# A change to a kernel

A Trainium2 kernel in raw Bass. Each change is traced through the code before it is run; then its result is given, and at the end why.

## The inputs

From the reference program:

~~~python
D_MODEL = 1024
BATCH = 1
SEQ = 1024
DEPTH = 2
N_EVEN = (DEPTH + 1) // 2
N_ODD = DEPTH // 2
DN_ALPHA = (2.0 * DEPTH) ** 0.25
DN_BETA = (8.0 * DEPTH) ** -0.25
RNN_WIDTH = D_MODEL // 2
RNN_HEADS = 8
RNN_HEAD_DIM = RNN_WIDTH // RNN_HEADS
CONV_WIDTH = 4
RG_C = 8.0
MLA_HEADS = 8
MLA_NOPE = 64
MLA_ROPE = 32
MLA_V = 64
MLA_Q_RANK = D_MODEL // 4
MLA_KV_RANK = D_MODEL // 8
MLA_WIDTH = MLA_HEADS * MLA_V
ROPE_THETA = 10000.0
Q_BLOCK = 128
AB_WIDTH = RNN_WIDTH + MLA_WIDTH
AB_IN = RNN_WIDTH + AB_WIDTH + MLA_Q_RANK + MLA_KV_RANK + MLA_ROPE
SSD_INNER = 2 * D_MODEL
SSD_HEAD_DIM = 64
SSD_HEADS = SSD_INNER // SSD_HEAD_DIM
SSD_GROUPS = 4
SSD_STATE = 128
SSD_CHUNK = 128
SSD_CONV_DIM = SSD_INNER + 2 * SSD_GROUPS * SSD_STATE
SSD_IN = SSD_INNER + SSD_CONV_DIM + SSD_HEADS
DEPTH_2 = 1
MIX_WIDTH = D_MODEL
ATTN_WIDTH = MIX_WIDTH // 2
SSM_WIDTH = MIX_WIDTH - ATTN_WIDTH
HEAD_DIM = 64
N_HEADS = ATTN_WIDTH // HEAD_DIM
BLOCK = 128
SSM_GROUP = 16
D_FF = 2816
def setup_inputs(seed=0):
    out = dict(first_inputs(seed))
    for name, value in second_inputs(seed + 1).items():
        if name != "x":
            out[name + "_2"] = value
    return out
def setup_inputs(seed=0):
    import zlib
    import numpy as np
    out = dict(_drawn_inputs(seed))
    spreads = {}
    factors = {'ab_conv_b': 2.693,
     'ab_gate_a_b': 8.0,
     'ab_gate_x_b': 8.0,
     'mla_q_norm': 8.0,
     'mla_kv_norm': 8.0,
     'ssd_conv_b': 4.148,
     'a_re_2': 200.0,
     'b_glu_2': 23.167,
     'ffn2_post_g_2': 3.542,
     'a_im_2': 33.296,
     'log_dt_2': 37.944,
     'b_re_2': 45.32,
     'b_im_2': 46.936,
     'c_re_2': 45.472,
     'c_im_2': 46.256}
    for name, (base, spread) in spreads.items():
        noise = np.random.default_rng([zlib.crc32(name.encode()), seed]).standard_normal(out[name].shape)
        drawn = base * np.exp(spread * noise) if base else spread * noise
        out[name] = __import__('jax').numpy.asarray(drawn.astype(out[name].dtype))
    for name, factor in factors.items():
        out[name] = (out[name] * factor).astype(out[name].dtype)
    return out
~~~

## The kernel

This version passes the check below. Parts that the changes do not touch are left out, as marked.

~~~python
import math
from contextlib import ExitStack
import numpy as np
import concourse.bass as bass
from concourse import mybir
F32 = mybir.dt.float32
F32R = mybir.dt.float32r
I32 = mybir.dt.int32
ALU = mybir.AluOpType
ACT = mybir.ActivationFunctionType
P = 128
SEQ = 1024
# ... lines 13 to 29 left out
ATT_HEADS, HD = 8, 64
NEG = -1.0e30
S5_GROUPS, S5_STATE, S5_CH = 32, 64, 16
S5_T = 8
S5_N = SEQ // S5_T
S5_Q = S5_GROUPS // 2
B_IN = 0
B_OUT = B_IN + 16
B_DT = B_OUT + KT
B_SSD = B_DT + 1
SSD_BLOCKS = 18
B_FFN1 = B_SSD + SSD_GROUPS * SSD_BLOCKS
SSD_AHEAD = 3
def _ssd_order():
    order = [(0, "in", j) for j in range(SSD_AHEAD)]
    for g in range(SSD_GROUPS):
        order += [(g, "in", j) for j in range(SSD_AHEAD, 6)]
        order += [(g, "z", j) for j in range(4)]
        if g + 1 < SSD_GROUPS:
            order += [(g + 1, "in", j) for j in range(SSD_AHEAD)]
        order += [(g, "out", m) for m in range(KT)]
    return {what: B_SSD + n for n, what in enumerate(order)}
SSD_AT = _ssd_order()
SSD_OUT = frozenset(b for (_, kind, _), b in SSD_AT.items() if kind == "out")
FFN_HEAD = 4
FFN_QUADS = (FT - FFN_HEAD) // 2
FFN_BLOCKS = 4 * FFN_HEAD + KT * (len(FFN_PARTS) + 1)
MIX_HEAD = 6
B_MIX = B_FFN1 + FFN_BLOCKS
B_GLU = B_MIX + 16 + MIX_HEAD
B_MIXOUT = B_GLU + 4
B_FFN2 = B_MIXOUT + 2 * KT
B_END = B_FFN2 + FFN_BLOCKS
VEC = {}
def _vec_layout():
    at = 0
    for name, n in (("conv_w", 16), ("conv_b", 4), ("ga_b", 4), ("gx_b", 4), ("lam", 4), ("qn", 2), ("kvn", 1),
                    ("ln1_g", 8), ("ln1_b", 8), ("ssd", SSD_GROUPS * 34), ("ln2_g", 8), ("ln2_b", 8),
                    ("f1_pre", 8), ("f1_post", 8), ("m_pre", 8), ("m_post", 8), ("f2_pre", 8), ("f2_post", 8),
                    ("dsk", 4), ("bglu", 4), ("dtb", 32), ("alog", 32), ("ssd_d", 32)):
        VEC[name] = (at, n)
        at += n
    return at
VEC_COLS = _vec_layout()
class Steps:
    def __init__(self, eng, sem):
        self.eng, self.sem, self.n, self.i, self.per = eng, sem, 0, None, 0
    def __call__(self, ins):
        self.n += 1
        ins.then_inc(self.sem, 1)
        return self.n
    def wait(self, mark=None):
        k = self.n if mark is None else mark
        self.eng.wait_ge(self.sem, k if self.i is None else k + self.i * self.per)
    def link(self, ins):
        self(ins)
        self.wait()
    def enter(self, i, per):
        self.i, self.per, self.start = i, per, self.n
    def leave(self, turns):
        assert self.n - self.start == self.per, (self.n - self.start, self.per)
        self.n, self.i = self.start + turns * self.per, None
def build(nc, ins, out):
    ctx = ExitStack()
    with ctx:
        _build(nc, ctx, ins, out)
def _build(nc, ctx, ins, out):
    sems = {}
    def sem(name):
        if name not in sems:
            sems[name] = ctx.enter_context(nc.semaphore(name))
        return sems[name]
    base = 16512
    def at(name, kib, shape, dt=F32):
        return nc.alloc_sbuf_tensor_at(name, shape, dt, offset=base + int(kib * 1024))
    WS = at("WS", 0, [P, 2, 1024])
    WH = at("WH", 8, [P, 2, 1024], F32R)
    WL = at("WL", 16, [P, 2, 1024], F32R)
    IDENT = at("IDENT", 24, [P, P])
    ONES = at("ONES", 24.5, [P, P])
# ... lines 110 to 115 stand in the diff
    EDX = at("EDX", 29.75, [P, TT, SSD_HEADS])
    CDEC = at("CDEC", 30.75, [P, TT, SSD_HEADS])
    ACC = at("ACC", 32, [P, KT, SEQ])
    XH = at("XH", 64, [P, KT, SEQ], F32R)
    XL = at("XL", 96, [P, KT, SEQ], F32R)
    HH = at("HH", 128, [P, KT, SEQ], F32R)
    HL = at("HL", 160, [P, KT, SEQ], F32R)
    T = [at(f"T{k}", 192 + 4 * k, [P, SEQ]) for k in range(3)]
    DTT = at("DTT", 204, [P, TT, SSD_HEADS])
    ADT = at("ADT", 205, [P, TT, SSD_HEADS])
    ECS = at("ECS", 206, [P, TT, SSD_HEADS])
    XIN = at("XIN", 128, [P, TT, D])
    G = at("G", 128, [P, KT, SEQ])
    Y = at("Y", 160, [P, KT, SEQ])
    RGR, RGI, RGAA = (at(n, 32 + 8 * k, [P, 2, SEQ]) for k, n in enumerate(("RGR", "RGI", "RGAA")))
    RGSQ = at("RGSQ", 56, [P, SEQ])
    BD = at("BD", 60, [P, 2, 4, P])
    LB = [at(f"LB{k}", 152 + 4 * k, [P, SEQ]) for k in range(2)]
    POSI = at("POSI", 200, [P, SEQ], I32)
    QT = [at(f"QT{k}", 64 - 32 * k, [P, 2, SEQ]) for k in range(2)]
    KTT = [at(f"KTT{k}", 72 - 32 * k, [P, 2, SEQ]) for k in range(2)]
    RTMP = at("RTMP", 48, [P, 2, SEQ])
    VTOK = at("VTOK", 80, [P, TT, 512])
    PP = at("PP", 96, [P, 2, SEQ])
    PODD = at("PODD", 120, [P, SEQ])
    PT = [at(f"PT{k}", 104 + 8 * k, [P, 2, SEQ]) for k in range(2)]
    SEL, SELD = at("SEL", 124, [16, TT, P]), at("SELD", 60, [16, TT, P])
    ROWS = at("ROWS", 206.5, [16, P])
    SUMS = at("SUMS", 29.5, [P, 32])
    YFIRST = at("YFIRST", 29.75, [P, HALF])
    WUQ = at("WUQ", 204, [P, 2, 2, P])
    WUKV = at("WUKV", 200, [P, 1024])
    WK = at("WK", 206, [P, 2, NOPE])
    COS = at("COS", 192, [P, SEQ])
    SIN = at("SIN", 196, [P, SEQ])
    BIAS = at("BIAS", 200, [P, SEQ])
    YGH = at("YGH", 176, [P, 4, SEQ], F32R)
    YGL = at("YGL", 144, [P, 4, SEQ], F32R)
    XST = at("XST", 128, [P, 4, SEQ])
    SYT = at("SYT", 128, [P, TT, GW])
    BT = at("BT", 144, [P, SEQ])
    CT = at("CT", 148, [P, SEQ])
    BTOK = at("BTOK", 152, [P, TT, P])
    PREV = at("PREV", 156, [P, GW])
    YOS = at("YOS", 158, [P, GW])
    ZT = at("ZT", 160, [P, 4, SEQ])
    XTOK = at("XTOK", 176, [P, TT, GW])
    DEC = [at(f"DEC{k}", 192 + 4 * k, [P, HPG, P]) for k in range(2)]
    XDD = [at(f"XDD{k}", 200 + 2 * k, [P, GW]) for k in range(2)]
    DTE_, DTS_, DTQ = (at(f"DTX{k}", 192 + k, [P, TT * SSD_HEADS]) for k in range(3))
    CSROW = at("CSROW", 195, [P, 2, P])
    DTR = at("DTR", 196, [P, SEQ])
    NCS = at("NCS", 205, [P, TT, SSD_HEADS])
    MQ = at("MQ", 128, [P, 4, SEQ])
    MK = at("MK", 144, [P, 4, SEQ])
    MV = at("MV", 160, [P, TT, 512])
    MU = at("MU", 176, [P, 4, SEQ])
    DIST = at("DIST", 192, [P, SEQ])
    LOGC = at("LOGC", 196, [P, SEQ])
    DBIAS = at("DBIAS", 64, [P, 4, SEQ])
    UG = at("UG", 64, [P, S5_GROUPS, P])
    GP = at("GP", 80, [P, 2, S5_Q, P])
    TOE = at("TOE", 80, [P, S5_GROUPS, P])
    GIN = at("GIN", 96, [P, S5_Q, 2, P])
    RMT = at("RMT", 192, [P, S5_Q, S5_N])
    TMP = at("TMP", 154, [P, S5_Q // 2, S5_N])
    CA = at("CA", 128, [P, 2, S5_Q, S5_T + 1, S5_CH])
    RE = at("RE", 8, [P, S5_Q, S5_N])
    RI = at("RI", 16, [P, S5_Q, S5_N])
    REH, RIH = (at(n, 192 + 4 * k, [P, S5_Q // 2, S5_N]) for k, n in enumerate(("REH", "RIH")))
    RTH = at("RTH", 200, [P, S5_Q // 2, S5_N // 2])
    CAB = [at(f"CAB{k}", 180 + 4.5 * k, [P, 2, 4, S5_T + 1, S5_CH]) for k in range(2)]
    GPM = at("GPM", 32, [P, 2, S5_Q, P])
    SR = at("SR", 146, [P, S5_Q // 2, S5_N])
    SI = at("SI", 150, [P, S5_Q // 2, S5_N])
    K0S = at("K0S", 160, [16, S5_GROUPS, P])
    VR = at("VR", 48, [P, S5_Q, S5_N])
    VI = at("VI", 56, [P, S5_Q, S5_N])
    CTMP = at("CTMP", 189, [P, 4, S5_T + 1, S5_CH])
    GTMP = at("GTMP", 61, [P, 4, S5_T, S5_CH])
# ... lines 196 to 272 left out
    def half(h):
        return slice(0, SEQ) if h is None else slice(h * HALF, (h + 1) * HALF)
# ... lines 275 to 313 left out
    def norm_rows(pe, name, i=None, bufs=T):
        turn, sq0, kts = NORM[name]
        d_sq = 0 if i is None else i * kts
        for k in range(kts):
            pe.wait_ge(SQ, sq0 + k + 1 + d_sq)
            for h in range(2):
                last = nc.tensor.matmul(PA[:, h * HALF:(h + 1) * HALF], ONES[:], bufs[k % 2][:, h * HALF:(h + 1) * HALF],
# ... lines 321 to 326 left out
    def const_pool(pool, st):
# ... lines 328 to 330 left out
        st(ms(ONES[:], 1.0))
# ... lines 332 to 339 left out
        st(sel(out=GT[:], in_=ONES[:], compare_op=ALU.is_gt, fill=0.0, base=0, pattern=[[-1, P]], channel_multiplier=1))
        st(sel(out=LE[:], in_=ONES[:], compare_op=ALU.is_ge, fill=0.0, base=0, pattern=[[1, P]], channel_multiplier=-1))
# ... lines 342 to 496 left out
    def rope_tensor(pe):
# ... lines 498 to 500 left out
        nc.tensor.matmul(PB[:, 0:1], SM[0:1, 0:P], ONES[0:1, 0:1], start=True, stop=True)
        nc.tensor.matmul(PB[:, 1:2], SM[0:1, P:2 * P], ONES[0:1, 0:1], start=True, stop=True).then_inc(ROPE_F, 1)
# ... lines 503 to 920 left out
    def project(pe, i, c):
        bank, order = chunk_bank(i, c), chunk_order(i)
# ... lines 923 to 934 left out
        if c < 4:
            pe.wait_ge(WQL[c // 2], 64 * i + 64)
            for kt in range(2):
                last = nc.tensor.matmul(bank, WUQ[:, c // 2, kt], Y[:, 4 + kt, h], start=(kt == 0), stop=(kt == 1))
        else:
            for s in range(2):
                pe.wait_ge(WQL[s], 64 * i + 64)
            last = nc.tensor.matmul(bank, WK[:].rearrange("p s c -> p (s c)"), Y[:, 6, h], start=True, stop=True)
        last.then_inc(QKP, 1)
    def project_scalar(act, i, c):
        bank, h, t = chunk_bank(i, c), half(c % 2), (i + 1) % 2
        act.wait_ge(QKP, 6 * i + chunk_order(i).index(c) + 1)
        if c < 4:
            nc.scalar.activation(QT[t][0:NOPE, c // 2, h], bank[0:NOPE], ACT.Copy)
            nc.scalar.activation(RTMP[RR, c // 2, h], bank[RS_], ACT.Copy).then_inc(QKC, 1)
        else:
            nc.scalar.activation(KTT[t][0:NOPE, 0, h], bank[0:NOPE], ACT.Copy)
            nc.scalar.activation(KTT[t][0:NOPE, 1, h], bank[NOPE:P], ACT.Copy).then_inc(QKC, 1)
    def project_vector(dve, st, i, c):
# ... lines 954 to 956 left out
        bank, h, t, s = chunk_bank(i, c), half(c % 2), (i + 1) % 2, c // 2
        dve.wait_ge(QKC, 6 * i + chunk_order(i).index(c) + 1)
        st(tt(QT[t][RR, s, h], bank[RR], COS[RR, h], ALU.mult))
# ... lines 960 to 971 left out
    def mla_beside_scalar(act, v):
        for _, i, c in mla_chunks(v):
            project_scalar(act, i, c)
    def mla_between(dve, st, v):
        if v < 4 * TT:
            for _, i, c in mla_chunks(v):
# ... lines 978 to 1101 left out
    def ln_tensor(pe, turn, name):
        sq0 = NORM[name][1]
        pe.wait_ge(LN_VECTOR, LN_TURN * turn + MSUM + 1)
        for h in range(2):
            nc.tensor.matmul(PB[:, half(h)], ONES[:], T[2][:, half(h)], start=True, stop=True).then_inc(MROW, 1)
        for h in range(2):
            for k in range(KT):
                pe.wait_ge(SQ, sq0 + KT * h + k + 1)
                nc.tensor.matmul(PA[:, half(h)], ONES[:], SQB[:, k, half(h)], start=(k == 0), stop=(k == KT - 1)).then_inc(SUMMED, 1)
# ... lines 1111 to 1155 left out
    def dt_tensor(pe, part):
# ... lines 1157 to 1175 left out
        else:
# ... lines 1177 to 1180 left out
            nc.tensor.matmul(PB[:, 0:N_DT], ONES[:], adt, start=True, stop=True)
# ... lines 1182 to 1563 left out
    def post_rows(pe, u, h):
        pe.wait_ge(P_SUM, 14 * (u - 1) + 7 * h + 7)
        nc.tensor.matmul(PA[:, half(h)], ONES[:], RPS[u][:, h], start=True, stop=True).then_inc(P_ROWS, 1)
# ... lines 1567 to 1610 left out
    def pre_rows(pe, u, h):
        pe.wait_ge(Q_SUM, 14 * u + 7 * h + 7)
        nc.tensor.matmul(PB[:, half(h)], ONES[:], RPRE[:, half(h)], start=True, stop=True).then_inc(Q_ROWS, 1)
# ... lines 1614 to 1754 left out
    QUAD_OF = {A11: "B11", S2: "T2", S1: "T1", S3: "T3", A12: "B21", A22: "T4", S4: "B22"}
    BANKS = ((PS[0][:, LO_H], PS[0][:, HI_H], PS[1][:, LO_H]), (PS[1][:, HI_H], PA[:, LO_H], PA[:, HI_H]))
    BANK_OF = {A11: 0, S2: 1, S1: 2, S3: 1, A12: 0, A22: 1, S4: 2}
# ... lines 1758 to 1762 left out
    class Rows:
        def __init__(self, part, kind):
            self.part, self.kind = part, kind
        def __getitem__(self, at_):
            _, k, c = at_
# ... lines 1768 to 1848 left out
    def quads_tensor(pe, turn, b0):
        for b in (b0 + 4 * FFN_HEAD - 2, b0 + 4 * FFN_HEAD - 1):
            pe.wait_ge(PS_READ[b % 2], times(b))
        for n in range(QUADS):
            g, banks = QUADS * turn + n, BANKS[n % 2]
            for j in range(7):
# ... lines 1855 to 1867 left out
                hi, lo, bank = quad("hi", QUAD_OF[j]), quad("lo", QUAD_OF[j]), banks[BANK_OF[j]]
                for k in range(4):
                    for t, (w, x) in enumerate(((PH, hi), (PH, lo), (PL, hi))):
                        last = nc.tensor.matmul(bank, w[:, j, k * P:(k + 1) * P], x[:, k],
# ... lines 1872 to 2391 left out
    def u_loads(eng):
# ... lines 2393 to 2395 left out
        for j in range(S5_T):
            eng.dma_start(UG[16 * j:16 * j + 16], u[j]).then_inc(UGL, 16)
# ... lines 2398 to 2404 left out
    def y_stores(eng, k):
# ... lines 2406 to 2408 left out
        for j in range(S5_T):
            eng.dma_start(y[j][:, g], UG[16 * j:16 * j + 16, g]).then_inc(YD, 16)
# ... lines 2411 to 2429 left out
    def s5_rates(dve, st, n):
# ... lines 2431 to 2457 left out
        elif n == 2:
# ... lines 2459 to 2464 left out
            for _ in range(3):
# ... lines 2466 to 2513 left out
            L(tt(W3, W1, ARE, ALU.mult))
            L(tt(W4, wim, AIM, ALU.mult))
            L(tt(W3, W3, W4, ALU.add))
            L(tt(W3, W3, W2, ALU.mult))
            L(tt(W4, wim, ARE, ALU.mult))
            L(tt(W5, W1, AIM, ALU.mult))
            L(tt(W4, W4, W5, ALU.subtract))
            L(tt(W4, W4, W2, ALU.mult))
        elif part == 2:
            over_c = lambda t: t.unsqueeze(2).broadcast_to([P, S5_Q, S5_CH])
            cmul(st, (BB[:, 0], BB[:, 1]), (over_c(W3), over_c(W4)), (BR[:, 0], BR[:, 1]), BTMP[:])
        else:
            for k in range(2 * part - 4, min(2 * part - 2, S5_T + 1)):
                cmul(st, (PW[:, 0, k], PW[:, 1, k]), (PW[:, 0, k - 1], PW[:, 1, k - 1]), (PW[:, 0, 1], PW[:, 1, 1]), W1)
            if part == 6:
                for k in range(S5_T):
                    L(v.tensor_copy(RPW[:, :, k], PW[:, :, S5_T - 1 - k]))
                v.tensor_copy(EP[:, 3:4], EP[:, 0:1]).then_inc(SMALL_V, 1)
    def s5_vector(dve, st):
        v = nc.vector
        tt, stt, ts = v.tensor_tensor, v.scalar_tensor_tensor, v.tensor_scalar
        L = st.link
        L(v.tensor_copy(RMT[:], XX.unsqueeze(2).broadcast_to([P, S5_Q, S5_N])))
        L(v.memset(RMT[:, :, 0:1], 0.0))
        sr, si = SR[:].rearrange("p q n -> p (q n)"), SI[:].rearrange("p q n -> p (q n)")
        for h, (pr, pi) in enumerate(((PA, PB), (PS[0], PS[1]))):
            flat = lambda t: t[:, 8 * h:8 * h + 8].rearrange("p q n -> p (q n)")
            dve.wait_ge(S5_PRODUCTS, S5S + h + 1)
            L(tt(flat(VR), pr[:], flat(RE), ALU.mult))
            L(tt(sr, pi[:], flat(RI), ALU.mult))
            L(tt(flat(VR), flat(VR), sr, ALU.add))
            L(tt(flat(VI), pi[:], flat(RE), ALU.mult))
            tt(si, pr[:], flat(RI), ALU.mult).then_inc(S5ROT, 1)
            dve.wait_ge(S5ROT, h + 1)
            L(tt(flat(VI), flat(VI), si, ALU.subtract))
        for k in range(4):
            q, w = slice(4 * k, 4 * k + 4), slice(4 * (k % 2), 4 * (k % 2) + 4)
            flat = lambda t, c: t[:, c].rearrange("p q n -> p (q n)")
            st(v.tensor_tensor_scan(flat(SR, w), flat(RMT, q), flat(VR, q), 0.0, ALU.mult, ALU.add))
            L(v.tensor_tensor_scan(flat(SI, w), flat(RMT, q), flat(VI, q), 0.0, ALU.mult, ALU.add))
            for t in (VR, VI):
                L(v.memset(t[:, q, 0:1], 0.0))
            old, new = slice(0, S5_N - 1), slice(1, S5_N)
            cmul(st, (VR[:, q, new], VI[:, q, new]), (SR[:, w, old], SI[:, w, old]), (RE[:, q, old], RI[:, q, old]), TMP[:, w, old])
            v.tensor_copy(EP[:, 3:4], EP[:, 0:1]).then_inc(S5_RESULTS, 1)
        dve.wait_ge(S5_RESULTS, S5V + 4)
        for m in range(2):
            split_lo(dve, B_GLU + m, cols=512)
        for k in range(4):
            dve.wait_ge(S5YL[k], YL_BASE[k] + 16)
            stt(S5Y[:, k], MU[:, k], vec("dsk", k), S5Y[:, k], ALU.mult, ALU.add).then_inc(S5_RESULTS, 1)
            dve.wait_ge(S5ACT, 2 * k + 2)
            tt(ZL[:, k], ZF[:, k], ZH[:, k].bitcast(F32), ALU.subtract).then_inc(S5_RESULTS, 1)
        for m in range(4):
            b = B_GLU + m
            dve.wait_ge(PS_READ[b % 2], times(b))
            tt(ACC[:, 4 + m], ZF[:, m], T[m % 2][:], ALU.mult).then_inc(S5_RESULTS, 1)
            split_lo(dve, b + 2, cols=cols_of(b + 2))
        dve.wait_ge(S5_RESULTS, S5GLU + 4)
        for k in range(KT):
            dve.wait_ge(S5ACT, S5MIXED + k + 1)
            tt(XL[:, k], ACC[:, k], XH[:, k].bitcast(F32), ALU.subtract).then_inc(S5_RESULTS, 1)
        tail_vector(dve, 2, False)
    def s5_scalar(act, st):
        for k in range(4):
            act.wait_ge(S5_PRODUCTS, S5GT + k + 1)
            nc.scalar.activation(GIN[:, 4 * k:4 * k + 4].rearrange("p q r m -> p (q r m)"), PAB[k % 2][:], ACT.Copy).then_inc(S5_COPIES, 1)
        for k in range(4):
            act.wait_ge(S5_PRODUCTS, S5K + k + 1)
            nc.scalar.activation(s5_half(K0S, k)[0:16], s5_bank(k)[0:16], ACT.Copy).then_inc(S5_COPIES, 1)
        def copy_y(k):
            for r in range(2):
                act.wait_ge(S5_PRODUCTS, S5Yp + 2 * k + r + 1)
                dst = UG[:, 8 * k:8 * k + 8].rearrange("p (q r) m -> p q r m", r=2)[:, :, r]
                src = s5_bank(2 * (k // 2) + r)[:, 4 * (k % 2):4 * (k % 2) + 4]
                nc.scalar.activation(dst, src, ACT.Copy).then_inc(S5_COPIES, 1)
        def gelu(k):
            act.wait_ge(S5_RESULTS, S5YZ + 2 * k + 1)
            nc.scalar.activation(by_place(ZF[:, k]), S5Y[:, k].rearrange("p (j n) -> p n j", j=S5_T), ACT.Gelu_apprx_tanh).then_inc(S5ACT, 1)
            act.wait_ge(S5ACT, 2 * k + 1)
# ... lines 2594 to 2607 stand in the diff
            b = B_GLU + m
            act.wait_ge(BLOCK_DONE[b % 2], times(b))
            if m >= 2:
                act.wait_ge(S5_RESULTS, S5GLU + m - 1)
            nc.scalar.activation(T[m % 2][:], PS[b % 2][:], ACT.Sigmoid, bias=vec("bglu", m)).then_inc(PS_READ[b % 2], 1)
            split_hi(act, b + 2, cols=cols_of(b + 2))
        for k in range(KT):
            if k >= 4:
# ... lines 2616 to 2621 stand in the diff
        for k in range(4):
            if k >= 2:
                pe.wait_ge(S5_COPIES, S5GIN + k - 1)
            for t in range(8):
                q, ri = 4 * k + t // 2, t % 2
                last = nc.tensor.transpose(PAB[k % 2][:, t * P:(t + 1) * P], GP[:, ri, q], IDENT[:])
            last.then_inc(S5_PRODUCTS, 1)
        pe.wait_ge(UGL, 16 * S5_T)
        pe.wait_ge(S5_COPIES, S5GIN + 4)
        pairs = ((PA, PB), (PS[0], PS[1]))
        for h, pair in enumerate(pairs):
            for t in range(8):
                q = 8 * h + t
                for ri in range(2):
                    for r in range(2):
                        rows = slice(64 * r, 64 * r + 64)
                        last = nc.tensor.matmul(pair[ri][rows, t * P:(t + 1) * P], GIN[:, q, ri, rows], UG[:, 2 * q + r], start=True, stop=True)
            last.then_inc(S5_PRODUCTS, 1)
        pe.wait_ge(S5LD, 80)
        for h, pair in enumerate(pairs):
            pe.wait_ge(S5ROT, h + 1)
            for t in range(8):
                for ri in range(2):
                    for r in range(2):
                        rows = slice(64 * r, 64 * r + 64)
                        last = nc.tensor.matmul(pair[r][0:16, t * P:(t + 1) * P], BBK[rows, ri, 8 * h + t],
                                                CA[rows, ri, 8 * h + t, 0:S5_T].rearrange("p k c -> p (k c)"),
                                                start=(ri == 0), stop=(ri == 1))
                        if t == 7 and ri == 1:
                            last.then_inc(S5_PRODUCTS, 1)
        for k in range(4):
# ... lines 2653 to 2658 stand in the diff
                q, c = 4 * k + t, slice((4 * (k % 2) + t) * P, (4 * (k % 2) + t + 1) * P)
                y = [pair[r][:, c] for r in range(2)]
                for r in range(2):
                    nc.tensor.matmul(y[r], TOE[:, 2 * q + r], UG[:, 2 * q + r], start=True, stop=False)
                for ri, s in enumerate((VR, VI)):
                    for r in range(2):
                        rows = slice(64 * r, 64 * r + 64)
                        last = nc.tensor.matmul(y[r], CA[rows, ri, q, 1:].rearrange("p k c -> p (k c)"), s[rows, q],
                                                start=False, stop=(ri == 1))
                        if t == 3 and ri == 1:
                            last.then_inc(S5_PRODUCTS, 1)
        pe.wait_ge(S5_COPIES, S5YC + 8)
        for m in range(4):
            block_products(pe, B_GLU + m, ZH, ZL, kt=4, after=(lambda k: pe.wait_ge(S5_RESULTS, S5YZ + 2 * k + 2)) if m == 0 else None)
        tail_tensor(pe, 2, XH, XL, KT, lambda k: pe.wait_ge(S5_RESULTS, MIXL + k + 1))
    def s5_sync(sp):
        wg = ins["w_glu_2"][0].rearrange("(k p) c -> p k c", p=P)
        for b in (mix_block(14), mix_block(15)):
            sp.wait_ge(BLOCK_DONE[b % 2], times(b))
        sp.dma_start(RE[:].rearrange("p (h q) n -> p h q n", h=2), RATE_D[0].rearrange("h p q n -> p h q n")).then_inc(S5LD, 16)
        sp.dma_start(RI[:].rearrange("p (h q) n -> p h q n", h=2), RATE_D[1].rearrange("h p q n -> p h q n")).then_inc(S5LD, 16)
        sp.wait_ge(S5POOL, 1)
        sp.dma_start(GP[:], GPM[:]).then_inc(S5LD, 16)
        for b in (mix_block(14), mix_block(15)):
            sp.wait_ge(PS_READ[b % 2], times(b))
        sp.dma_start(BBK[:], BB[:]).then_inc(S5LD, 16)
        for m in range(2):
            load_block(sp, B_GLU + m, wg[:, :, m * P:(m + 1) * P], cols=512, kt=4)
        u_loads(sp)
        sp.wait_ge(S5LD, 64)
        sp.wait_ge(S5SP, 128)
        sp.wait_ge(SCORED, 64)
        sp.dma_start(CA[:], CA_D).then_inc(S5LD, 16)
        for k in range(4):
            y_stores(sp, k)
            y_load(sp, k)
        for m in range(2, 4):
            load_block(sp, B_GLU + m, wg[:, :, m * P:(m + 1) * P], cols=512, kt=4)
        wo = ins["w_mix_out_2"][0].rearrange("(k p) c -> p k c", p=P)
        for m in range(2 * KT):
            load_block(sp, B_MIXOUT + m, wo[:, :, (m % KT) * P:(m % KT + 1) * P])
    FTURN, FCOPY, OUT_DMA = sem("final_turned"), sem("final_copied"), sem("out_stored")
    DG = at("DG", 200, [P, KT, P])
    OUT_BANKS = (PB, PS[0], PS[1], PA)
    def out_gains(pool):
        for k in range(KT):
            i_ = nc.gpsimd.tensor_scalar(DG[:, k], IDENT[:], vec("f2_post", k), None, ALU.mult)
        i_.then_inc(S5POOL, 1)
    def out_residual(pe, i):
        if i == 0:
            pe.wait_ge(RESID, RES_COUNT[3])
        if i == 1:
            pe.wait_ge(P_RSTD, 5)
        if i >= 2:
            pe.wait_ge(FCOPY, i - 1)
        for k in range(KT):
            last = nc.tensor.transpose(PAB[1 - i % 2][:, k * P:(k + 1) * P], RL_X[:, k, (4 + i) * P:(5 + i) * P], IDENT[:])
        last.then_inc(FTURN, 1)
    def out_residual_copy(act, i):
        act.wait_ge(FTURN, i + 1)
        nc.scalar.activation(OB[:, 4 + i], PAB[1 - i % 2][:], ACT.Copy).then_inc(FCOPY, 1)
    def out_turn(pe, t):
        pe.wait_ge(XRDY, place(2, 0, KT - 1))
        pe.wait_ge(FCOPY, t + 4 if t else 3)
        for k in range(KT):
            last = nc.tensor.transpose(PB[:, k * P:(k + 1) * P], ACC[:, k, t * P:(t + 1) * P], IDENT[:])
        last.then_inc(FTURN, 1)
    def out_copy(act, t):
        act.wait_ge(FTURN, t + 5)
        nc.scalar.activation(OB[:, t], PB[:], ACT.Copy).then_inc(FCOPY, 1)
    def out_scaled(pe, i):
        t = 4 + i
        if i == 0:
            for b in (B_END - 2, B_END - 1):
                pe.wait_ge(PS_READ[b % 2], times(b))
            pe.wait_ge(FCOPY, 8)
            pe.wait_ge(S5POOL, 4)
        if i == 3:
            pe.wait_ge(P_RSTD, 6)
        for k in range(KT):
            last = nc.tensor.matmul(OUT_BANKS[i][:, k * P:(k + 1) * P], ACC[:, k, t * P:(t + 1) * P], DG[:, k], start=True, stop=True)
        last.then_inc(FTURN, 1)
    def out_tensor(pe):
        out_scaled(pe, 0)
        pe.wait_ge(P_SUM, 14 * 2 + 7 + 7)
        for i in range(4):
            last = nc.tensor.matmul(PA[:, i:i + 1], RPS[3][:, 1, i * P:(i + 1) * P], ONES[:, 0:1], start=True, stop=True)
# ... lines 2746 to 2767 left out
    def _(sp):
# ... lines 2769 to 2779 left out
    def _(pool):
# ... lines 2781 to 2804 left out
    def _(pe):
# ... lines 2806 to 2819 left out
    def _(act):
# ... lines 2821 to 2836 left out
    def _(dve):
# ... lines 2838 to 2866 left out
~~~

## The check

Each version is built for the chip and then run in the instruction-level simulator with its race detector on. The run must end, and the outputs must be finite and agree with the reference within bounds. A version can fail by a data race, a semaphore race, a deadlock, NaN or inf, wrong values, a read of memory that it has not written, or a refusal by the build. The simulator fills memory that was never written with NaN and refuses most reads of bytes that still belong to an earlier tile.

## Change 1, to the kernel above

~~~diff
--- before.py
+++ after.py
@@ -110,6 +110,7 @@
     GT = at("GT", 25, [P, P])
     LE = at("LE", 25.5, [P, P])
     CMASK = at("CMASK", 26, [P, P])
+    CONSTS = at("CONSTS", 24, [P, 512])
     VT = at("VT", 26.5, [P, VEC_COLS])
     SM = at("SM", 28.25, [P, 320])
     EP = at("EP", 29.65625, [P, 24])
@@ -2594,14 +2595,14 @@
             nc.scalar.activation(ZH[:, k], ZF[:, k], ACT.Copy).then_inc(S5ACT, 1)
         copy_y(0)
         copy_y(1)
+        copy_y(2)
         act.wait_ge(S5_RESULTS, S5V + 4)
         for m in range(2):
             split_hi(act, B_GLU + m, cols=512)
         act.wait_ge(S5TOE, 16 * S5_T)
         gelu(0)
-        copy_y(2)
+        copy_y(3)
         gelu(1)
-        copy_y(3)
         gelu(2)
         gelu(3)
         for m in range(4):
@@ -2616,6 +2617,9 @@
                 act.wait_ge(S5_RESULTS, S5GLU + k - 3)
             nc.scalar.activation(XH[:, k], ACC[:, k], ACT.Copy).then_inc(S5ACT, 1)
         tail_scalar(act, st, 2)
+    def keep_busy(bank, n):
+        for _ in range(n):
+            nc.tensor.matmul(bank, ONES[:], CONSTS[:], start=True, stop=True)
     def s5_tensor(pe):
         pe.wait_ge(NORM_Y, 16)
         pe.wait_ge(S5LD, 64)
@@ -2653,6 +2657,8 @@
             h, pair = k // 2, pairs[k // 2]
             if k % 2 == 0:
                 pe.wait_ge(S5_COPIES, S5KC + 2 * h + 2)
+            keep_busy(pair[0][:, half(k % 2)], 10 if k == 0 else 2)
+            if k % 2 == 0:
                 pe.wait_ge((UD, S5TOE)[h], (16, 0)[h] + 16 * S5_T)
             pe.wait_ge(S5_RESULTS, S5V + k + 1)
             for t in range(4):
~~~

### Trace

1. Hunks in diff order.
- `CONSTS` is a new name at 24 KiB, [P, 512] fp32.
- In `s5_scalar`, `copy_y(2)` moves ahead of the `S5V + 4` wait, the two `split_hi` calls, the `S5TOE` wait and `gelu(0)`. `copy_y(3)` moves ahead of `gelu(1)`.
- `keep_busy(bank, n)` is added: n matmuls of `ONES` by `CONSTS`, with no increment.
- In the y loop of `s5_tensor`, `keep_busy` runs between the `S5_COPIES` wait and the `UD`/`S5TOE` wait. It runs 10 times for k=0, otherwise 2.

2. Which bytes does `CONSTS` name, and who wrote them? It is 512 × 4 = 2048 bytes per partition, from 24 to 26 KiB. `IDENT` fills 24–24.5, `ONES` 24.5–25, `GT` 25–25.5 and `LE` 25.5–26; `CMASK` starts at 26. `const_pool` writes `ONES`, `GT` and `LE` in printed lines. `IDENT` is written in a left-out line but is already read by `nc.tensor.transpose(..., GP[:, ri, q], IDENT[:])` earlier in the same PE stream. No printed tensor other than these occupies 24–26. Left-out declarations cannot be checked. PE reaches this place after `S5LD` 64, and SP issued the `GP` load only after `S5POOL`, a Pool signal made long after the constants. The contents are zeros and ones, so the products are finite.

3. Is the matmul legal? The stationary operand is [128,128] and the moving one [128,512], both fp32 in SBUF from partition 0. The output `pair[0][:, half(k % 2)]` is 512 fp32, 2048 bytes. The halves start at 0 and 2048 bytes of the tensor, so each is one bank. The Trainium skill's PSUM page sets one bank per matmul output, and this meets it.

4. Does a `keep_busy` write hit a bank still being read?
- k=0: PA low. The K0S copies read `s5_bank(k)[0:16]`; `pe.wait_ge(S5_COPIES, S5KC + 2)` precedes and covers copies 0 and 1. DVE's rotation reads of PA ended before `S5ROT` 1, which PE waited for earlier.
- k=1: PA high. No new wait, but the same copies drained both halves. ACT may be in `copy_y(0)`, which reads columns 0–511, the other bank.
- k=2: PS[0] low, after `S5KC + 4`; DVE's reads are covered by `S5ROT` 2. `copy_y(0)` and `copy_y(1)` read PA and PB.
- k=3: PS[0] high. `copy_y(2)`, now earlier, reads `[:, 0:4]` of the [8,128] view, the low bank.
No reader shares a bank with the filler.

5. Could the filler leave a sum behind in y? Each `y[r]` begins with `TOE` by `UG`, `start=True`, overwriting its columns and clearing the bank's bits. Its accumulations finish before the next t starts. The skill states that matmuls complete in program order, so the ones-product lands first. In the low bank at k=0, columns 0–511 are all rewritten by t=0..3; at k=1, columns 512–1023.

6. Did splitting the `if` lose a wait? For k=0, `UD` ≥ 16 + 128 still precedes the real products; for k=2, `S5TOE` ≥ 128 does. `S5_RESULTS` stays for every k.

7. Can `copy_y(2)` hang ACT in its new place? It needs `S5Yp + 5` and `S5Yp + 6`. PE at k=2 needs `S5KC + 4`, already issued by ACT; `S5TOE` 128; and `S5V + 3`. DVE's scan loop has no wait on ACT. After `copy_y(1)`, PE needs nothing further from ACT until `S5YC + 8`. The issuer of the TOE loads is left out, but it is not in ACT's printed stretch ahead of the moved call, and nothing printed ties it to `split_hi`. No cycle is visible.

8. Can `copy_y(3)` hang between `gelu(0)` and `gelu(1)`? PE at k=3 needs `S5V + 4`, from DVE alone. `gelu(0)` needs S5Y part 0, fed by SP from `copy_y(0)`. SP's stores run 0,1,2,3, so store 3 waits on an ACT call whose predecessors need only load 0. Progress holds, with the inner waits of `y_load` left out.

9. Do the counted values keep their meaning? Copies are still issued 0,1,2,3, so `S5_COPIES` thresholds match; gelus are still 0–3 for `S5ACT`. `copy_y(2)` no longer follows ACT's own `S5TOE` wait, but it follows products that PE made after that wait. It writes `UG[:, 16:24]`, with each parity r written only after PE's last product of that parity. `gelu(0)` still follows the `S5TOE` wait, and `split_hi` still follows `S5V + 4`, protecting `RE` beneath `WH`.

10. Weighing: no fault emerges. The riskiest access is the full-height write to PA and PS[0], closed by `pe.wait_ge(S5_COPIES, S5KC + 2 * h + 2)` and the two-bank split. The remaining doubt is left-out lines that might place something over `GT`/`LE` or tie the TOE loads to ACT. The forecast is a pass.

Verdict before the run: it passes the check (chance of passing: 89 in 100).

### Result

The version read memory that it had not written, or went out of bounds.

~~~text
RuntimeError: Attempt to read data for sbuf tensor CONSTS_57 (id: 14) accessed memory that's potentially conflicting with
  - IDENT_52 (line 104, 
~~~

## Trying a fix

The message refuses a read through `CONSTS_57` because its memory conflicts with `IDENT_52`; the list is cut after that first entry. `CONSTS` covers 24 to 26 KiB, where `IDENT`, `ONES`, `GT` and `LE` each hold 512 bytes per partition. Those names wrote the bytes; nothing is ever written through `CONSTS`. The added declaration and the moving operand `CONSTS[:]` in `keep_busy` set the refusal off, since initialised bytes still belong to their writers' names. The repair needs 512 fp32 columns read under the name that wrote them. `CA` supplies them: SP fills it as the fifth `S5LD` load, PE waits for 80, and the same PE stream reads `CA` before and after every filler. The constants' declarations and their left-out uses then stay untouched.

~~~diff
--- before.py
+++ after.py
@@ -111,5 +111,4 @@
     LE = at("LE", 25.5, [P, P])
     CMASK = at("CMASK", 26, [P, P])
-    CONSTS = at("CONSTS", 24, [P, 512])
     VT = at("VT", 26.5, [P, VEC_COLS])
     SM = at("SM", 28.25, [P, 320])
@@ -2619,6 +2618,7 @@
         tail_scalar(act, st, 2)
     def keep_busy(bank, n):
+        moving = CA[:, 0].rearrange("p q k c -> p (q k c)")[:, 0:512]
         for _ in range(n):
-            nc.tensor.matmul(bank, ONES[:], CONSTS[:], start=True, stop=True)
+            nc.tensor.matmul(bank, ONES[:], moving, start=True, stop=True)
     def s5_tensor(pe):
         pe.wait_ge(NORM_Y, 16)
~~~

Every filler now reads `ONES` and `CA` under their own names. `CA[:, 0]` has 16 × 9 × 16 = 2304 contiguous columns, so 512 fit, and the output still fills one bank. `CA` must stay intact until the k=3 products anyway, and each filler precedes products that read it. The filler counts and semaphore counts do not move. The remaining risk is a fault in the moved copies or the PSUM overlap, which the refusal may have hidden; the traced waits make that unlikely. Chance of passing: 88 in 100.

The patched version passed the check.

The run confirms that a moving operand read under its writer's name, `CA`, ends the refusal, with the filler counts and the moved copies kept; the patched version was not run on a chip. The patch removes the refused read and adds no wait. It does so for the check alone: the filler's products are overwritten in both versions, so the outputs do not depend on which operand it reads. It gives up the constant operand: the filler's values now depend on the data in `CA`.

## Why change 1 failed

The rule that decides the case comes from the check's text and the message: bytes belong to the tensor that last wrote them, and most reads through another tensor's name are refused, this one among them, whatever the bytes hold. Before the change, the printed matmuls and transposes read these constants only through `ONES` and `IDENT`.

A chip has no owner for SBUF bytes, and `start=True` products overwrite the filler. So only the checker objects; the failing version on a chip was not run.

The trace in hindsight. Step 2 went wrong. It asked "Which bytes does `CONSTS` name, and who wrote them?" and answered with writers under four other names, then closed on "The contents are zeros and ones, so the products are finite." That settles the values and leaves out the name. The check's text and a diff that gives `CONSTS` a declaration and one read, with no write, showed the failure before the run.

Step 10 repeated the gap: it called the PSUM write the riskiest access, while the new SBUF read was. Its doubt about something placed "over `GT`/`LE`" looked for an unseen overlap when the printed one sufficed. The bank, wait and count steps 3 to 9 hold. The patched version keeps the same moves of `copy_y`, the same filler count and the same split `if`, and it passes, which supports them.

To carry over. When a change declares a new fixed-address tensor over existing ones, look for a write through the new name before its first read; for most reads, valid contents written under the old names do not satisfy this simulator.
